# A change to a kernel

A Trainium2 kernel in Tile for eight cores. Each change is traced through the code before it is run; then its result is given, and at the end why.

## The inputs

From the reference program:

~~~python
D_MODEL = 1024
BATCH = 1
SEQ = 1024
DEPTH = 1
CHUNK = 64
MEM_LEN = 256
CONV_DIM = D_MODEL
CONV_WIDTH = 3
SB_HEADS = 16
SB_HEAD_DIM = 64
SB_DIM = SB_HEADS * SB_HEAD_DIM
SB_BLOCK = 128
X_HEADS = 4
X_HEAD_DIM = 256
X_DIM = X_HEADS * X_HEAD_DIM
N_BRANCH = 3
D_FF = 4 * D_MODEL
EPS = 1e-6
IN_SPLITS = [CONV_DIM, CONV_DIM, CONV_DIM, SB_DIM, SB_DIM, SB_DIM, X_DIM, N_BRANCH * D_MODEL]
IN_COLS = int(sum(IN_SPLITS))
kernel_name = "hybrid_conv_stickbreaking_memxattn_block"
_drawn_inputs = setup_float32
def setup_float32(seed: int = 0) -> dict:
    key = jax.random.key(0)
    ks = jax.random.split(key, 20)
    f32 = jnp.float32
    def nrm(k, shape, fan_in):
        return jax.random.normal(k, shape, f32) * (fan_in ** -0.5)
    def gain(k, shape):
        return 1.0 + 0.02 * jax.random.normal(k, shape, f32)
    L = DEPTH
    return {
        "x": jax.random.normal(ks[0], (BATCH, SEQ, D_MODEL), f32),
        "mem": jax.random.normal(ks[1], (BATCH, MEM_LEN, D_MODEL), f32),
        "g_mix": gain(ks[2], (L, D_MODEL)),
        "g_mem": gain(ks[3], (L, D_MODEL)),
        "w_in": nrm(ks[4], (L, D_MODEL, IN_COLS), D_MODEL),
        "conv_w": nrm(ks[5], (L, CONV_WIDTH, CONV_DIM), CONV_WIDTH),
        "w_conv_out": nrm(ks[6], (L, CONV_DIM, D_MODEL), CONV_DIM),
        "w_sb_out": nrm(ks[7], (L, SB_DIM, D_MODEL), SB_DIM),
        "q_norm_g": gain(ks[8], (L, X_HEAD_DIM)),
        "k_norm_g": gain(ks[9], (L, X_HEAD_DIM)),
        "w_mem_kv": nrm(ks[10], (L, D_MODEL, 2 * X_DIM), D_MODEL),
        "w_x_out": nrm(ks[11], (L, X_DIM, D_MODEL), X_DIM),
        "w_out": nrm(ks[12], (L, D_MODEL, D_MODEL), D_MODEL),
        "g_mlp": gain(ks[13], (L, D_MODEL)),
        "w_up": nrm(ks[14], (L, D_MODEL, D_FF), D_MODEL),
        "w_down": nrm(ks[15], (L, D_FF, D_MODEL), D_FF),
    }
def setup_float32(seed=0):
    import zlib
    import numpy as np
    out = dict(_drawn_inputs(seed))
    spreads = {}
    factors = {'g_mix': 2.896, 'g_mem': 8.0, 'q_norm_g': 8.0, 'k_norm_g': 8.0, 'g_mlp': 12.154}
    for name, (base, spread) in spreads.items():
        noise = np.random.default_rng([zlib.crc32(name.encode()), seed]).standard_normal(out[name].shape)
        drawn = base * np.exp(spread * noise) if base else spread * noise
        out[name] = __import__('jax').numpy.asarray(drawn.astype(out[name].dtype))
    for name, factor in factors.items():
        out[name] = (out[name] * factor).astype(out[name].dtype)
    return out
def setup_inputs():
    return {k: jnp.asarray(v).astype(jnp.bfloat16) for k, v in setup_float32(0).items()}
~~~

## The kernel

This version passes the check below.

~~~python
import concourse.bass as bass
import concourse.tile as tile
from concourse import mybir
from concourse.libnrt import ArmIdentity
from concourse.masks import make_identity
from concourse.replica_groups import get_dma_mask_from_physical
BF = mybir.dt.bfloat16
F16 = mybir.dt.float16
F32 = mybir.dt.float32
ACT = mybir.ActivationFunctionType
ALU = mybir.AluOpType
AX = mybir.AxisListType
GROUPS = [list(range(8))]
EPS = 1e-6
ZMAX = 44.0
NBIG = 15
NBIG2 = 3
FILL = [(1, 1), (1, 1), (2, 1), (2, 1), (1, 1), (1, 1)] + [(2, 1)] * 8
def input_shard_spec():
    eight = ("core_a", "core_b", "hbm")
    return {
        "w_mem_kv": (None, None, eight),
        "conv_w": (None, None, eight),
    }
def kernel(tc, ins, outs):
    nc = tc.nc
    ENG = mybir.EngineType
    with tc.manual_schedule(engines={ENG.PE, ENG.Activation, ENG.DVE, ENG.Pool, ENG.SP}):
        _kernel(tc, nc, ins, outs)
def _kernel(tc, nc, ins, outs):
    x = ins["x"][0]
    mem = ins["mem"][0]
    w_in = ins["w_in"][0]
    out = outs[0][0]
    chain = []
    def after(d, first):
        tc.add_manual_dep(
            d.ins, first.ins.name,
            mybir.DependencyInfo(mybir.DependencyClass.Sync, mybir.DependencyReason.DATA),
            reason="pace the loads",
        )
    pace = [3]
    def load(depth=0, **dma):
        d = nc.sync.dma_start(**dma)
        depth = depth or pace[0]
        if len(chain) >= depth:
            after(d, chain[-depth])
        chain.append(d)
    with (
        tc.tile_pool(name="const", bufs=1) as const,
        tc.tile_pool(name="keep", bufs=1) as keep,
        tc.tile_pool(name="wbig", bufs=NBIG) as wbig,
    ):
        psum_cm = tc.tile_pool(name="psum", bufs=1, space=bass.MemoryType.PSUM)
        psum = psum_cm.__enter__()
        def ps(name, shape=(128, 512), dt=F32, tag="ps", bufs=3):
            return psum.tile(list(shape), dt, tag=tag, name=name, bufs=bufs)
        def slot(name, pool=wbig):
            return pool.tile([128, 4096], BF, tag="w", name=name)
        def whalf(t, src, h):
            src = src.rearrange("(k p) n -> p k n", p=128)
            v = t[:].rearrange("p (k n) -> p k n", k=4)
            for q in range(2):
                load(out=v[:, 2 * q : 2 * q + 2, :], in_=src[:, 4 * h + 2 * q : 4 * h + 2 * q + 2, :])
            return v
        def wdown(t, i, h):
            src = ins["w_down"][0][:, 256 * i : 256 * i + 256].rearrange("(k p) n -> p k n", p=128)
            v = t[:].rearrange("p (k n) -> p k n", k=16)
            for q in range(2):
                load(out=v[:, 8 * q : 8 * q + 8, :], in_=src[:, 16 * h + 8 * q : 16 * h + 8 * q + 8, :])
            return v
        kvall = slot("kvall")[:].rearrange("p (r f) -> p r f", r=8)
        wt = {}
        wt["w_x_out"] = [slot(f"w_x_out{h}") for h in range(2)]
        hT = [slot(f"hT{h}")[:].rearrange("p (r k t) -> p r k t", r=8, k=4) for h in range(2)]
        for nm in ("w_conv_out", "w_sb_out", "w_out"):
            wt[nm] = [slot(f"{nm}{h}") for h in range(2)]
        pa_cm = tc.tile_pool(name="pha", bufs=1)
        pa = pa_cm.__enter__()
        p0_cm = tc.tile_pool(name="p0", bufs=1)
        p0 = p0_cm.__enter__()
        warm = p0.tile([128, 512], BF, name="warm")
        nc.vector.memset(warm[:], 0.0)
        pwarm = ps("pwarm")
        def spin(n):
            for _ in range(n):
                nc.tensor.matmul(pwarm[:], warm[:, 0:128], warm[:], start=True, stop=True)
        memt = [p0.tile([128, 1024], BF, name=f"memt{i}") for i in range(2)]
        nc.scalar.dma_start(out=memt[0][:], in_=mem[0:128, :])
        vga = const.tile([16, 128], BF, name="vga")
        nc.scalar.dma_start(out=vga[0:8, :], in_=ins["g_mix"].rearrange("o (k p) -> (o k) p", p=128))
        nc.scalar.preload_act_table_set("natural_log_exp_and_others")
        sp_id = nc.sync.partition_id()
        xown = p0.tile([128, 1024], BF, name="xown")
        load(out=xown[:], in_=x[bass.ds(sp_id * 128, 128), :])
        load(out=memt[1][:], in_=mem[128:256, :])
        wkv = p0.tile([128, 8, 256], BF, name="wkv")
        load(out=wkv[:], in_=ins["w_mem_kv"][0].rearrange("(k p) n -> p k n", p=128))
        wg = {}
        def load_win(name, group):
            t = pa.tile([128, 8, 128], BF, tag="win", name="w_" + name, bufs=7)
            load(
                out=t[:],
                in_=w_in[:, bass.ds(sp_id * 128 + group * 1024, 128)].rearrange("(k p) n -> p k n", p=128),
            )
            wg[name] = t
        load_win("q", 3)
        load_win("k", 4)
        first_k = chain[-1]
        load_win("v", 5)
        ident = const.tile([128, 128], BF, name="ident")
        make_identity(nc, ident[:])
        nc.gpsimd.dma_start(out=vga[8:16, :], in_=ins["g_mem"].rearrange("o (k p) -> (o k) p", p=128))
        vec = const.tile([15, 128], BF, name="vec")
        nc.gpsimd.dma_start(out=vec[8:10, :], in_=ins["q_norm_g"].rearrange("o (k p) -> (o k) p", p=128))
        nc.gpsimd.dma_start(out=vec[10:12, :], in_=ins["k_norm_g"].rearrange("o (k p) -> (o k) p", p=128))
        nc.gpsimd.dma_start(out=vec[0:8, :], in_=ins["g_mlp"].rearrange("o (k p) -> (o k) p", p=128))
        nc.gpsimd.dma_start(out=vec[12:15, :], in_=ins["conv_w"][0])
        epsc = const.tile([128, 1], F32, name="epsc")
        nc.vector.memset(epsc[:], EPS)
        onesb = const.tile([128, 1], BF, name="onesb")
        nc.vector.memset(onesb[:], 1.0)
        tri = const.tile([128, 128], F16, name="tri")
        ones = const.tile([128, 128], F16, name="ones")
        msk = const.tile([128, 128], F32, name="msk")
        nc.vector.memset(ones[:], -1.0)
        nc.vector.memset(msk[:], ZMAX)
        gmix = const.tile([128, 16], F32, name="gmix")
        vcol = const.tile([128, 15], F32, name="vcol")
        gqk = const.tile([128, 2], F32, name="gqk")
        def rstd_of(pool, ss, n, width, name):
            r = pool.tile([128, width], F32, tag="rstd", name=name, bufs=4)
            nc.scalar.activation(out=r[:], in_=ss, func=ACT.Ln, scale=1.0 / n, bias=epsc[:])
            nc.scalar.activation(out=r[:], in_=r[:], func=ACT.Exp, scale=-0.5)
            return r
        ox = keep.tile([128, 8, 128], BF, name="ox")
        xoT = keep.tile([128, 8, 128], BF, name="xoT")
        mg = keep.tile([128, 8, 128], F32, name="mg")
        names = ("h0", "h1", "kv", "q", "g2", "u", "g0", "g1", "s")
        recv = {n: keep.tile([128, 8, 128], BF, name="recv_" + n)[:] for n in names[3:]}
        recv["kv"] = kvall
        for h in range(2):
            recv[f"h{h}"] = hT[h].rearrange("p r k t -> p r (k t)")
        qT = pa.tile([128, 1024], BF, name="qT")
        kT = pa.tile([128, 1024], BF, name="kT")
        vt = pa.tile([128, 8, 128], BF, name="vt")
        pay = pa.tile([128, 512], BF, name="pay")
        cc_cm = tc.collective(
            replica_groups=GROUPS, shared_outs=[recv[n] for n in names], sems=len(names), stream="a"
        )
        cc = cc_cm.__enter__()
        def exchange(n, src, **how):
            sem = cc.sems[names.index(n)]
            inc = cc.remote_dma_broadcast_einops(recv[n], src, remote_sem=sem, **how)
            cc.wait_inc(sem, inc, acquire=[recv[n]])
        def a2a(n, src):
            exchange(n, src[:], rearrange="R P S F -> S P R F")
        spin(7)
        pga = ps("pga", (128, 16), BF)
        nc.tensor.transpose(pga[:], vga[:], ident[0:16, 0:16])
        def stats(src, ss):
            junk = p0.tile([128, 1024], BF, tag="junk", name="junk", bufs=1)
            nc.scalar.activation(out=junk[:], in_=src[:], func=ACT.Square, accum_out=ss)
        def transp(src, dst, g, ks=range(8)):
            pt = ps("pt", (128, 8, 128), BF, tag="z", bufs=2)
            for i, k in enumerate(ks):
                nc.tensor.transpose(pt[:, i, :], src[:, k * 128 : k * 128 + 128], ident[:])
            n = len(ks)
            if g is None:
                nc.scalar.activation(out=dst, in_=pt[:, 0:n, :], func=ACT.Copy)
            else:
                return nc.vector.tensor_tensor(
                    out=dst, in0=pt[:, 0:n, :], in1=g.unsqueeze(2).to_broadcast([128, n, 128]), op=ALU.mult
                )
        memT = p0.tile([128, 8, 256], BF, name="memT")
        mss = p0.tile([128, 2], F32, name="mss")
        oss = p0.tile([128, 2], F32, name="oss")
        orst = p0.tile([128, 1], F32, name="orst")
        ajunk = p0.tile([128, 1024], BF, name="ajunk")
        cut = 640
        nc.scalar.activation(out=ajunk[:, 0:cut], in_=xown[:, 0:cut], func=ACT.Square, accum_out=oss[:, 0:1])
        nc.vector.scalar_tensor_tensor(
            out=ajunk[:, cut:1024], in0=xown[:, cut:1024], scalar=1.0, in1=xown[:, cut:1024],
            op0=ALU.mult, op1=ALU.mult, accum_out=oss[:, 1:2],
        )
        nc.vector.tensor_scalar(
            out=oss[:, 1:2], in0=oss[:, 1:2], scalar1=1.0 / 1024, scalar2=EPS, op0=ALU.mult, op1=ALU.add
        )
        nc.vector.tensor_copy(out=gmix[:], in_=pga[:])
        nc.scalar.activation(out=orst[:], in_=oss[:, 0:1], func=ACT.Ln, scale=1.0 / 1024, bias=oss[:, 1:2])
        nc.scalar.activation(out=orst[:], in_=orst[:], func=ACT.Exp, scale=-0.5)
        hn = [p0.tile([128, 512], BF, name=f"hn{h}") for h in range(2)]
        hown = p0.tile([128, 8, 128], BF, name="hown")
        spin(3)
        for h in range(2):
            nc.vector.tensor_scalar(
                out=hn[h][:], in0=xown[:, 512 * h : 512 * h + 512], scalar1=orst[:], scalar2=None, op0=ALU.mult
            )
        for h in range(2):
            pt = ps("pt", (128, 4, 128), BF, tag="z", bufs=2)
            for k in range(4):
                nc.tensor.transpose(pt[:, k, :], hn[h][:, k * 128 : k * 128 + 128], ident[:])
            n = 4 if h else 2
            nc.vector.tensor_tensor(
                out=hown[:, 4 * h : 4 * h + n, :], in0=pt[:, 0:n, :],
                in1=gmix[:, 4 * h : 4 * h + n].unsqueeze(2).to_broadcast([128, n, 128]), op=ALU.mult,
            )
            for k in range(n, 4):
                nc.scalar.activation(out=hown[:, k, :], in_=pt[:, k, :], func=ACT.Copy, scale=gmix[:, k : k + 1])
            exchange(
                f"h{h}", hown[:, 4 * h : 4 * h + 4, :].rearrange("p k t -> p (k t)"), repeat="R P F -> S P R F"
            )
        nc.gpsimd.affine_select(
            out=tri[:], in_=ones[:], compare_op=ALU.is_ge, fill=0.0, base=0,
            pattern=[[-1, 128]], channel_multiplier=1,
        )
        nc.gpsimd.affine_select(
            out=msk[:], in_=msk[:], compare_op=ALU.is_gt, fill=-30000.0, base=0,
            pattern=[[1, 128]], channel_multiplier=-1,
        )
        load_win("xq", 6)
        load_win("g2", 9)
        W = {}
        W["w_x_out"] = [whalf(wt["w_x_out"][h], ins["w_x_out"][0], h) for h in range(2)]
        for nm, g in (("ch", 0), ("cc", 2), ("cb", 1), ("g0", 7), ("g1", 8)):
            load_win(nm, g)
        for nm in ("w_conv_out", "w_sb_out", "w_out"):
            W[nm] = [whalf(wt[nm][h], ins[nm][0], h) for h in range(2)]
        def wup_half(i, h, pool=wbig):
            return whalf(slot(f"wup{i}_{h}", pool), ins["w_up"][0][:, i * 1024 : i * 1024 + 1024], h)
        pace[0] = 2
        wup = [[wup_half(i, h) for h in range(2)] for i in range(4)]
        wdn = [[wdown(slot("wdn0_0"), 0, 0)], [], [], []]
        for i in range(2):
            t = transp(memt[i], memT[:, :, i * 128 : i * 128 + 128], gmix[:, 8:16])
            if i == 0:
                after(first_k, t)
            stats(memt[i], mss[:, i : i + 1])
        rm = rstd_of(p0, mss[:], 1024, 2, "rm")
        pv = ps("pv", (128, 15), BF)
        nc.tensor.transpose(pv[:, 0:15], vec[:], ident[0:15, 0:15])
        nc.vector.tensor_copy(out=vcol[:], in_=pv[:, 0:15])
        nc.vector.scalar_tensor_tensor(
            out=gqk[:], in0=vcol[:, 8:10], scalar=1.0 / 16.0, in1=vcol[:, 10:12], op0=ALU.mult, op1=ALU.mult
        )
        pk = ps("pk", (128, 2, 256))
        buf = p0.tile([128, 2, 512], BF, name="buf")
        kvf = p0.tile([128, 2, 256], F32, name="kvf")
        kss = p0.tile([128, 2], F32, name="kss")
        kj = p0.tile([128, 256], BF, name="kj")
        for i in range(2):
            for k in range(8):
                nc.tensor.matmul(
                    pk[:, i, :], memT[:, k, i * 128 : i * 128 + 128], wkv[:, k, :], start=(k == 0), stop=(k == 7)
                )
        for i in range(2):
            nc.vector.tensor_scalar(
                out=kvf[:, i, :], in0=pk[:, i, :], scalar1=rm[:, i : i + 1], scalar2=None, op0=ALU.mult
            )
            nc.scalar.activation(out=kj[:], in_=kvf[:, i, :], func=ACT.Square, accum_out=kss[:, i : i + 1])
        nc.gpsimd.tensor_copy(out=buf[:, 1, :], in_=kvf[:].rearrange("p a b -> p (a b)"))
        rk = rstd_of(p0, kss[:], 256, 2, "rk")
        kn = p0.tile([128, 2, 256], BF, name="kn")
        for i in range(2):
            nc.vector.tensor_scalar(
                out=kn[:, i, :], in0=kvf[:, i, :], scalar1=rk[:, i : i + 1], scalar2=None, op0=ALU.mult
            )
        dv_id = nc.vector.partition_id()
        def kv_tail():
            pkt = ps("pkt", (128, 2, 256), BF)
            for i in range(2):
                for d in range(2):
                    nc.tensor.transpose(pkt[:, d, i * 128 : i * 128 + 128], kn[:, i, d * 128 : d * 128 + 128], ident[:])
            for d in range(2):
                nc.vector.tensor_scalar(
                    out=buf[:, 0, d * 256 : d * 256 + 256], in0=pkt[:, d, :], scalar1=gqk[:, d : d + 1],
                    scalar2=None, op0=ALU.mult,
                )
            nc.vector.tensor_copy(
                out=pay[:], in_=buf[:].rearrange("p a b -> p (a b)")[:, bass.ds((dv_id // 4) * 512, 512)]
            )
            exchange("kv", pay[:], repeat="R P F -> S P R F")
        def proj(name, j, done, p=None):
            p = p or ps("p_" + name)
            def part(a):
                for k in range(4):
                    nc.tensor.matmul(
                        p[:].rearrange("p (r t) -> p r t", r=4), wg[name][:, 4 * a + k, :],
                        hT[a][:, 4 * j : 4 * j + 4, k, :], start=(a + k == 0), stop=(a + k == 4),
                    )
            part(0)
            yield
            part(1)
            done(p)
            yield
        def q_proj(j):
            def q_done(p):
                nc.scalar.activation(out=qT[:, j * 512 : j * 512 + 512], in_=p[:], func=ACT.Copy, scale=0.125)
            yield from proj("q", j, q_done)
        def qkv(j):
            c = slice(j * 512, j * 512 + 512)
            move = (lambda o, i: nc.scalar.activation(out=o, in_=i, func=ACT.Copy)) if j == 0 else (
                lambda o, i: nc.vector.tensor_copy(out=o, in_=i))
            def k_done(p):
                nc.vector.tensor_copy(out=kT[:, c], in_=p[:])
            yield from proj("k", j, k_done)
            p = ps("p_v", (128, 4, 128))
            for i in range(4):
                tt = 4 * j + i
                for k in range(8):
                    nc.tensor.matmul(
                        p[:, i, :], hT[k // 4][:, tt, k % 4, :], wg["v"][:, k, :], start=(k == 0), stop=(k == 7)
                    )
                if i % 2:
                    if i == 3:
                        move(vt[:, 4 * j : 4 * j + 4, :], p[:])
                    yield
        def run(g, n=10**6):
            for _ in range(n):
                if next(g, 0) == 0:
                    return
        Q = [q_proj(j) for j in range(2)]
        run(Q[0], 1)
        run(Q[1], 1)
        transp(xown, xoT[:], None)
        run(Q[0])
        run(Q[1])
        kv_tail()
        run(qkv(0))
        p0_cm.__exit__(None, None, None)
        p1_cm = tc.tile_pool(name="p1", bufs=1, reuse_waits="tile")
        p1 = p1_cm.__enter__()
        def snd(name):
            return p1.tile([128, 8, 128], BF, tag="snd", name=name, bufs=4)
        def half(t, j):
            return t[:, 4 * j : 4 * j + 4, :].rearrange("p a b -> p (a b)")
        def xq_work():
            qxT = snd("qxT")
            for j in range(2):
                def done(p, j=j):
                    nc.vector.tensor_copy(out=half(qxT, j), in_=p[:])
                yield from proj("xq", j, done)
            a2a("q", qxT)
        def conv_work():
            cp = p1.tile([128, 1026], BF, name="cp")
            nc.gpsimd.memset(cp[:, 0:2], 0.0)
            uT = snd("uT")
            for j in range(2):
                lo = j * 512
                ch = p1.tile([128, 512], F32, tag="cv", name="ch", bufs=3)
                acc = p1.tile([128, 512], F32, tag="cv", name="acc", bufs=3)
                def h_done(p):
                    nc.scalar.activation(out=ch[:], in_=p[:], func=ACT.Copy)
                def c_done(p):
                    own = cp[:, lo + 2 : lo + 514]
                    nc.vector.tensor_tensor(out=own, in0=p[:], in1=ch[:], op=ALU.mult)
                    nc.gpsimd.tensor_scalar(
                        out=acc[:], in0=own, scalar1=vcol[:, 14:15], scalar2=None, op0=ALU.mult
                    )
                def b_done(p):
                    for w in (1, 0):
                        nc.vector.scalar_tensor_tensor(
                            out=acc[:], in0=cp[:, lo + w : lo + w + 512], scalar=vcol[:, 12 + w : 13 + w], in1=acc[:],
                            op0=ALU.mult, op1=ALU.add,
                        )
                    nc.vector.tensor_tensor(out=half(uT, j), in0=p[:], in1=acc[:], op=ALU.mult)
                yield from proj("ch", j, h_done)
                yield from proj("cc", j, c_done)
                yield from proj("cb", j, b_done)
            a2a("u", uT)
        def cross_work():
            qx = recv["q"]
            qsq = p1.tile([128, 8, 128], BF, tag="a", name="qsq", bufs=3)
            nc.gpsimd.tensor_tensor(out=qsq[:], in0=qx, in1=qx, op=ALU.mult)
            yield
            yield
            pss = ps("pss", (128, 4))
            for h in range(4):
                for d in range(2):
                    nc.tensor.matmul(pss[:, h : h + 1], qsq[:, 2 * h + d, :], onesb[:], start=(d == 0), stop=(d == 1))
            rq = rstd_of(p1, pss[:], 256, 4, "rq")
            mx = p1.tile([128, 4], F32, name="mx")
            den = p1.tile([128, 4], F32, name="den")
            nm = p1.tile([128, 4], F32, name="nm")
            pr = p1.tile([128, 4, 256], BF, name="pr")
            for hh in range(2):
                h2s = slice(2 * hh, 2 * hh + 2)
                p = ps("psc", (128, 2, 256))
                for i in range(2):
                    h = 2 * hh + i
                    for d in range(2):
                        nc.tensor.matmul(
                            p[:, i, :], qx[:, 2 * h + d, :], kvall[:, h, d * 256 : d * 256 + 256],
                            start=(d == 0), stop=(d == 1),
                        )
                nc.vector.tensor_reduce(out=mx[:, h2s], in_=p[:], axis=AX.X, op=ALU.max)
                nc.vector.scalar_tensor_tensor(
                    out=nm[:, h2s], in0=mx[:, h2s], scalar=-1.0, in1=rq[:, h2s], op0=ALU.mult, op1=ALU.mult
                )
                yield
                for i in range(2):
                    h = 2 * hh + i
                    nc.scalar.activation(
                        out=pr[:, h, :], in_=p[:, i, :], func=ACT.Exp, bias=nm[:, h : h + 1], scale=rq[:, h : h + 1],
                        accum_out=den[:, h : h + 1],
                    )
                yield
            yield
            rden = p1.tile([128, 4], F32, name="rden")
            nc.vector.reciprocal(out=rden[:], in_=den[:])
            for h in range(4):
                nc.gpsimd.tensor_scalar(
                    out=pr[:, h, :], in0=pr[:, h, :], scalar1=rden[:, h : h + 1], scalar2=None, op0=ALU.mult
                )
            yield
            yield
            yield
            ppt = ps("ppt", (128, 8, 128), BF)
            for h in range(4):
                for m in range(2):
                    nc.tensor.transpose(ppt[:, 2 * h + m, :], pr[:, h, m * 128 : m * 128 + 128], ident[:])
            prT = p1.tile([128, 8, 128], BF, name="prT")
            nc.vector.tensor_copy(out=prT[:], in_=ppt[:])
            yield
            yield
            for hf in range(2):
                p = ps("pox", (128, 4, 128))
                for c in range(4):
                    h, d = 2 * hf + c // 2, c % 2
                    for m in range(2):
                        nc.tensor.matmul(
                            p[:, c, :], kvall[:, 4 + h, m * 256 + d * 128 : m * 256 + d * 128 + 128],
                            prT[:, 2 * h + m, :], start=(m == 0), stop=(m == 1),
                        )
                nc.vector.tensor_copy(out=ox[:, 4 * hf : 4 * hf + 4, :], in_=p[:])
                yield
        soon = []
        def later(*steps):
            soon.append(list(steps))
        def tick():
            for steps in list(soon):
                steps.pop(0)()
                if not steps:
                    soon.remove(steps)
        def gate_work(n):
            gT = snd("gT" + n)
            for j in range(2):
                def done(p, j=j):
                    t = p1.tile([128, 512], F32, tag="cv", name="gf", bufs=3)
                    nc.vector.tensor_scalar(out=t[:], in0=p[:], scalar1=-ZMAX, scalar2=None, op0=ALU.max)
                    steps = [
                        lambda: nc.scalar.activation(out=t[:], in_=t[:], func=ACT.Exp, scale=-1.0),
                        lambda: nc.scalar.activation(out=t[:], in_=t[:], func=ACT.Ln, bias=1.0),
                        lambda: nc.scalar.activation(out=half(gT, j), in_=t[:], func=ACT.Exp, scale=-1.0),
                    ]
                    later(*steps, *([lambda: a2a(n, gT)] if j else []))
                yield from proj(n, j, done)
        def mm_T(w, rhs, tile, hf, ks, cs=range(4)):
            for c in cs:
                col = (4 * hf + c) * 128
                for k in ks:
                    nc.tensor.matmul(
                        tile[:, c, :], w[k // 4][:, k % 4, col : col + 128], rhs[:, k, :],
                        start=(k == 0 and c == 0), stop=(k == 7), skip_group_check=True,
                    )
        def branch(i, bank, pool):
            w, rhs, g = (("w_x_out", ox, "g2"), ("w_conv_out", recv["u"], "g0"), ("w_sb_out", recv["s"], "g1"))[i]
            for hf in range(2):
                p = bank("py")
                for c in (0, 2):
                    mm_T(W[w], rhs, p, hf, range(8), range(c, c + 2))
                    if c == 0:
                        yield
                hs = slice(4 * hf, 4 * hf + 4)
                if i == 0:
                    nc.vector.tensor_tensor(out=mg[:, hs, :], in0=p[:], in1=recv[g][:, hs, :], op=ALU.mult)
                else:
                    t = pool.tile([128, 4, 128], F32, tag="cv", name="mt", bufs=3)
                    nc.vector.tensor_tensor(out=t[:], in0=p[:], in1=recv[g][:, hs, :], op=ALU.mult)
                    nc.vector.tensor_tensor(
                        out=(mg if i == 1 else mgb)[:, hs, :], in0=t[:], in1=mg[:, hs, :], op=ALU.add
                    )
                yield
        def ps_bank(name):
            return ps(name, (128, 4, 128))
        oT = snd("oT")
        units = [(0, b) for b in (3, 2, 1, 0)] + [(1, b) for b in range(7, -1, -1)]
        st = {}
        acc_s = {0: None, 1: None}
        po = {}
        def s1(n):
            j, b = units[n]
            c0 = max(0, 128 * b - 512 * j)
            z = ps("z", (128, 2, 512), tag="z", bufs=2)
            for h in range(2):
                nc.tensor.matmul(
                    z[:, h, c0:512], kT[64 * h : 64 * h + 64, b * 128 : b * 128 + 128],
                    qT[64 * h : 64 * h + 64, j * 512 + c0 : j * 512 + 512],
                    start=True, stop=False, skip_group_check=True,
                )
            cc0 = c0
            if 128 * b >= 512 * j:
                zd = z[:, :, c0 : c0 + 128]
                nc.vector.tensor_tensor(
                    out=zd, in0=zd, in1=msk[:].unsqueeze(1).to_broadcast([128, 2, 128]), op=ALU.min
                )
                cc0 = c0 + 128
            if cc0 < 512:
                zr = z[:, :, cc0:512]
                nc.vector.tensor_scalar(out=zr, in0=zr, scalar1=ZMAX, scalar2=None, op0=ALU.min)
            e = p1.tile([128, 2, 512], F32, tag="e", name="e", bufs=1)
            nc.scalar.activation(out=e[:, :, c0:512], in_=z[:, :, c0:512], func=ACT.Exp)
            st[n] = (z, e, c0)
        def s1b(n):
            z, e, c0 = st[n]
            s = p1.tile([128, 2, 512], F16, tag="s", name="s", bufs=3)
            nc.scalar.activation(out=s[:, :, c0:512], in_=e[:, :, c0:512], func=ACT.Ln, bias=1.0)
            st[n] = (z, s, c0)
        def s2(n):
            j, b = units[n]
            z, s, c0 = st[n]
            prev = acc_s[j]
            for h in range(2):
                nc.tensor.matmul(
                    z[:, h, c0:512], tri[:], s[:, h, c0:512], start=False, stop=prev is None, skip_group_check=True
                )
            if prev is not None:
                old, o0 = prev
                for h in range(2):
                    nc.tensor.matmul(
                        z[:, h, o0:512], ones[:], old[:, h, o0:512], start=False, stop=True, skip_group_check=True
                    )
            if b > 0:
                if prev is None:
                    acc_s[j] = (s, c0)
                else:
                    new = p1.tile([128, 2, 512], F16, tag="sps", name="sps", bufs=2)
                    nc.vector.tensor_tensor(
                        out=new[:, :, o0:512], in0=old[:, :, o0:512], in1=s[:, :, o0:512], op=ALU.add
                    )
                    if c0 < o0:
                        nc.vector.tensor_copy(out=new[:, :, c0:o0], in_=s[:, :, c0:o0])
                    acc_s[j] = (new, c0)
            a = p1.tile([128, 2, 512], BF, tag="a", name="a", bufs=3)
            nc.scalar.activation(out=a[:, :, c0:512], in_=z[:, :, c0:512], func=ACT.Exp)
            st[n] = (a, c0)
        def s3(n):
            j, b = units[n]
            a, c0 = st.pop(n)
            first = j not in po
            if first:
                po[j] = ps("po", tag="o", bufs=1)
            for h in range(2):
                nc.tensor.matmul(
                    po[j][64 * h : 64 * h + 64, c0:512], vt[:, b, 64 * h : 64 * h + 64], a[:, h, c0:512],
                    start=first, stop=b == 0, skip_group_check=True,
                )
            if b == 0:
                nc.scalar.activation(out=half(oT, j), in_=po[j][:], func=ACT.Copy)
        def fillers():
            yield from qkv(1)
            yield from xq_work()
            C = conv_work()
            for _ in range(6):
                next(C)
                yield
            X = cross_work()
            def rest():
                yield from C
                yield from gate_work("g2")
                yield from gate_work("g0")
                yield from gate_work("g1")
            R = rest()
            while next(X, 0) is None:
                next(R, 0)
                yield
            yield from branch(0, ps_bank, p1)
            yield from R
        def ticking(g):
            for _ in g:
                tick()
                yield
        F = ticking(fillers())
        N = len(units)
        for n in range(N + 2):
            if n < N:
                s1(n)
            run(F, FILL[n][0])
            if 1 <= n <= N:
                s2(n - 1)
            if n < N:
                s1b(n)
            run(F, FILL[n][1])
            if n >= 2:
                s3(n - 2)
        a2a("s", oT)
        run(F)
        run(ticking(branch(1, ps_bank, p1)))
        cc_cm.__exit__(None, None, None)
        p1_cm.__exit__(None, None, None)
        pa_cm.__exit__(None, None, None)
        psum_cm.__exit__(None, None, None)
        psum_cm = tc.tile_pool(name="psumb", bufs=1, space=bass.MemoryType.PSUM, reuse_waits="tile")
        psum = psum_cm.__enter__()
        with (
            tc.tile_pool(name="phb", bufs=1, reuse_waits="tile") as pb,
            tc.tile_pool(name="wbig2", bufs=NBIG2, reuse_waits="tile") as wbig2,
        ):
            pace[0] = 3
            order = [(0, 1), (1, 0), (1, 1), (2, 0), (2, 1), (3, 0), (3, 1)]
            for n, (i, h) in enumerate(order):
                wdn[i].append(wdown(slot(f"wdn{i}_{h}", wbig2 if n < NBIG2 else wbig), i, h))
            def bank(name):
                return ps(name, (128, 4, 128), tag="b", bufs=6)
            mgb = pb.tile([128, 8, 128], BF, name="mgb")
            run(branch(2, bank, pb))
            x2 = pb.tile([128, 8, 128], BF, name="x2")
            h2 = pb.tile([128, 8, 128], BF, name="h2")
            xsq = pb.tile([128, 8, 128], BF, name="xsq")
            xg = pb.tile([128, 8, 128], BF, name="xg")
            nc.vector.tensor_tensor(
                out=xg[:], in0=xoT[:], in1=vcol[:, 0:8].unsqueeze(2).to_broadcast([128, 8, 128]), op=ALU.mult
            )
            late = []
            def x2_done(p, hf):
                for c in range(4):
                    k = 4 * hf + c
                    nc.vector.scalar_tensor_tensor(
                        out=h2[:, k, :], in0=p[:, c, :], scalar=vcol[:, k : k + 1], in1=xg[:, k, :],
                        op0=ALU.mult, op1=ALU.add,
                    )
                late.append((p, hf))
            px = [bank("px0"), bank("px1")]
            for hf in range(2):
                mm_T(W["w_out"], mgb, px[hf], hf, range(4))
            for hf in range(2):
                mm_T(W["w_out"], mgb, px[hf], hf, range(4, 8))
                x2_done(px[hf], hf)
            for p, hf in late:
                hs = slice(4 * hf, 4 * hf + 4)
                nc.vector.tensor_tensor(out=x2[:, hs, :], in0=p[:], in1=xoT[:, hs, :], op=ALU.add)
            nc.gpsimd.tensor_tensor(out=xsq[:], in0=x2[:], in1=x2[:], op=ALU.mult)
            aT = pb.tile([128, 32, 128], BF, name="aT")
            def up_done(i):
                def done(p, hf):
                    r = pb.tile([128, 4, 128], F32, tag="relu", name="relu", bufs=2)
                    nc.scalar.activation(out=r[:], in_=p[:], func=ACT.Relu)
                    nc.vector.tensor_tensor(
                        out=aT[:, 8 * i + 4 * hf : 8 * i + 4 * hf + 4, :], in0=r[:], in1=p[:], op=ALU.mult
                    )
                return done
            pu = [bank("pu0"), bank("pu1")]
            for hf in range(2):
                mm_T(wup[0], h2, pu[hf], hf, range(4))
            for hf in range(2):
                mm_T(wup[0], h2, pu[hf], hf, range(4, 8))
                up_done(0)(pu[hf], hf)
            for i in range(1, 4):
                for hf in range(2):
                    p = bank("pu")
                    mm_T(wup[i], h2, p, hf, range(8))
                    up_done(i)(p, hf)
            pms = ps("pms", (128, 1), tag="t", bufs=2)
            for k in range(8):
                nc.tensor.matmul(pms[:], xsq[:, k, :], onesb[:], start=(k == 0), stop=(k == 7))
            r2 = pb.tile([128, 1], F32, name="r2")
            nc.vector.tensor_scalar(out=r2[:], in0=pms[:], scalar1=1.0 / 1024, scalar2=EPS, op0=ALU.mult, op1=ALU.add)
            nc.vector.reciprocal(out=r2[:], in_=r2[:])
            x2t = pb.tile([128, 1024], BF, name="x2t")
            pxt = ps("px2t", (128, 8, 128), BF, tag="t", bufs=2)
            for k in range(8):
                nc.tensor.transpose(pxt[:, k, :], x2[:, k, :], ident[:])
            nc.vector.tensor_copy(out=x2t[:], in_=pxt[:].rearrange("p a b -> p (a b)"))
            ev = [slot(f"every{c}") for c in range(2)]
            for t in ev:
                nc.gpsimd.memset(t[:], 0.0)
            every = [ev[c // 2][:, (c % 2) * 2048 : (c % 2) * 2048 + 2048].rearrange("p (r f) -> p r f", r=8) for c in range(4)]
            with tc.collective(
                replica_groups=GROUPS, shared_outs=[e for e in every], sems=4, stream="b"
            ) as oc:
                arms = {a.logical: a for a in (ArmIdentity(k, n=128) for k in range(128))}
                for c in range(4):
                    cs = slice(256 * c, 256 * c + 256)
                    p = ps("pdn", (128, 256), tag="b", bufs=6)
                    for k in range(32):
                        nc.tensor.matmul(p[:], aT[:, k, :], wdn[c][k // 16][:, k % 16, :], start=(k == 0), stop=(k == 31))
                    mine = pb.tile([128, 256], BF, tag="mine", name="mine", bufs=4)
                    nc.vector.scalar_tensor_tensor(
                        out=mine[:], in0=p[:], scalar=r2[:], in1=x2t[:, cs], op0=ALU.mult, op1=ALU.add
                    )
                    for arm in tc.SwitchCoreId([mybir.EngineType.Pool], n=128):
                        rank = arm.logical % 8
                        first = arms[arm.logical - rank]
                        masks = [
                            get_dma_mask_from_physical(arms[first.logical + r].pa.phys, first.pa.phys)
                            for r in range(8)
                        ]
                        oc.remote_dma(
                            every[c][:, rank, :], mine[:], remote_sem=oc.sems[c], pid=first.pa.pnc,
                            routing_id=first.pa.rid, dma_engine_mask=masks[rank],
                        )
                        if rank == 0:
                            oc.wait_inc(oc.sems[c], sum(m.bit_count() for m in masks), acquire=[every[c]])
                    nc.sync.dma_start(out=out.rearrange("(r p) f -> p r f", p=128)[:, :, cs], in_=every[c])
        psum_cm.__exit__(None, None, None)
~~~

## The check

Each version is built for the chip and then run in the instruction-level simulator with its race detector on. The run must end, and the outputs must be finite and agree with the reference within bounds. A version can fail by a data race, a semaphore race, a deadlock, NaN or inf, wrong values, a read of memory that it has not written, or a refusal by the build. The simulator fills memory that was never written with NaN and refuses most reads of bytes that still belong to an earlier tile. Tile gives a tile its slot at its first write; tiles of one tag take their slots in the order in which the code first writes them, while other ready work may be reordered; a deadlock over slots is found when the kernel is built.

## Change 1, to the kernel above

~~~diff
--- before.py
+++ after.py
@@ -161,8 +161,8 @@
         def stats(src, ss):
             junk = p0.tile([128, 1024], BF, tag="junk", name="junk", bufs=1)
             nc.scalar.activation(out=junk[:], in_=src[:], func=ACT.Square, accum_out=ss)
-        def transp(src, dst, g, ks=range(8)):
-            pt = ps("pt", (128, 8, 128), BF, tag="z", bufs=2)
+        def transp(src, dst, g, ks=range(8), tag="z"):
+            pt = ps("pt", (128, 8, 128), BF, tag=tag, bufs=2 if tag == "z" else 3)
             for i, k in enumerate(ks):
                 nc.tensor.transpose(pt[:, i, :], src[:, k * 128 : k * 128 + 128], ident[:])
             n = len(ks)
@@ -200,13 +200,18 @@
             pt = ps("pt", (128, 4, 128), BF, tag="z", bufs=2)
             for k in range(4):
                 nc.tensor.transpose(pt[:, k, :], hn[h][:, k * 128 : k * 128 + 128], ident[:])
-            n = 4 if h else 2
-            nc.vector.tensor_tensor(
-                out=hown[:, 4 * h : 4 * h + n, :], in0=pt[:, 0:n, :],
-                in1=gmix[:, 4 * h : 4 * h + n].unsqueeze(2).to_broadcast([128, n, 128]), op=ALU.mult,
-            )
-            for k in range(n, 4):
-                nc.scalar.activation(out=hown[:, k, :], in_=pt[:, k, :], func=ACT.Copy, scale=gmix[:, k : k + 1])
+            if h == 0:
+                nc.vector.tensor_tensor(
+                    out=hown[:, 0:4, :], in0=pt[:], in1=gmix[:, 0:4].unsqueeze(2).to_broadcast([128, 4, 128]),
+                    op=ALU.mult,
+                )
+                for i in range(2):
+                    stats(memt[i], mss[:, i : i + 1])
+            else:
+                for k in range(4):
+                    nc.scalar.activation(
+                        out=hown[:, 4 + k, :], in_=pt[:, k, :], func=ACT.Copy, scale=gmix[:, 4 + k : 5 + k]
+                    )
             exchange(
                 f"h{h}", hown[:, 4 * h : 4 * h + 4, :].rearrange("p k t -> p (k t)"), repeat="R P F -> S P R F"
             )
@@ -232,10 +237,8 @@
         wup = [[wup_half(i, h) for h in range(2)] for i in range(4)]
         wdn = [[wdown(slot("wdn0_0"), 0, 0)], [], [], []]
         for i in range(2):
-            t = transp(memt[i], memT[:, :, i * 128 : i * 128 + 128], gmix[:, 8:16])
-            if i == 0:
-                after(first_k, t)
-            stats(memt[i], mss[:, i : i + 1])
+            t = transp(memt[i], memT[:, :, i * 128 : i * 128 + 128], gmix[:, 8:16], tag="z" if i else "ps")
+        after(first_k, t)
         rm = rstd_of(p0, mss[:], 1024, 2, "rm")
         pv = ps("pv", (128, 15), BF)
         nc.tensor.transpose(pv[:, 0:15], vec[:], ident[0:15, 0:15])
@@ -334,6 +337,14 @@
             return p1.tile([128, 8, 128], BF, tag="snd", name=name, bufs=4)
         def half(t, j):
             return t[:, 4 * j : 4 * j + 4, :].rearrange("p a b -> p (a b)")
+        soon = []
+        def later(*steps):
+            soon.append(list(steps))
+        def tick():
+            for steps in list(soon):
+                steps.pop(0)()
+                if not steps:
+                    soon.remove(steps)
         def xq_work():
             qxT = snd("qxT")
             for j in range(2):
@@ -351,23 +362,25 @@
                 acc = p1.tile([128, 512], F32, tag="cv", name="acc", bufs=3)
                 def h_done(p):
                     nc.scalar.activation(out=ch[:], in_=p[:], func=ACT.Copy)
+                def b_done(p):
+                    nc.scalar.activation(out=half(uT, j), in_=p[:], func=ACT.Copy)
                 def c_done(p):
                     own = cp[:, lo + 2 : lo + 514]
                     nc.vector.tensor_tensor(out=own, in0=p[:], in1=ch[:], op=ALU.mult)
                     nc.gpsimd.tensor_scalar(
                         out=acc[:], in0=own, scalar1=vcol[:, 14:15], scalar2=None, op0=ALU.mult
                     )
-                def b_done(p):
+                def taps(j=j, lo=lo, acc=acc):
                     for w in (1, 0):
                         nc.vector.scalar_tensor_tensor(
                             out=acc[:], in0=cp[:, lo + w : lo + w + 512], scalar=vcol[:, 12 + w : 13 + w], in1=acc[:],
                             op0=ALU.mult, op1=ALU.add,
                         )
-                    nc.vector.tensor_tensor(out=half(uT, j), in0=p[:], in1=acc[:], op=ALU.mult)
+                    nc.vector.tensor_tensor(out=half(uT, j), in0=half(uT, j), in1=acc[:], op=ALU.mult)
                 yield from proj("ch", j, h_done)
+                yield from proj("cb", j, b_done)
                 yield from proj("cc", j, c_done)
-                yield from proj("cb", j, b_done)
-            a2a("u", uT)
+                later(lambda: None, taps, *([lambda: a2a("u", uT)] if j else []))
         def cross_work():
             qx = recv["q"]
             qsq = p1.tile([128, 8, 128], BF, tag="a", name="qsq", bufs=3)
@@ -434,14 +447,6 @@
                         )
                 nc.vector.tensor_copy(out=ox[:, 4 * hf : 4 * hf + 4, :], in_=p[:])
                 yield
-        soon = []
-        def later(*steps):
-            soon.append(list(steps))
-        def tick():
-            for steps in list(soon):
-                steps.pop(0)()
-                if not steps:
-                    soon.remove(steps)
         def gate_work(n):
             gT = snd("gT" + n)
             for j in range(2):
~~~

### Trace

1. Hunks in order.
   - (a) `transp` gains `tag="z"` and picks `bufs=2 if tag == "z" else 3`. It touches PSUM tags "z" and "ps".
   - (b) In the `h` loop, h=0 scales all four blocks on VectorE and then runs both `stats(memt[i], ...)`. h=1 scales blocks 4 to 7 on ScalarE. This touches `hown`, `mss`, `junk` and `pt`.
   - (c) The `memt` loop drops `stats`, puts i=0 in tag "ps", and moves `after(first_k, t)` behind the loop.
   - (d) `soon`, `later` and `tick` are defined earlier; their second copy is removed.
   - (e) In `conv_work`, `b_done` copies the cb projection into `uT`, the order becomes ch, cb, cc, and the taps, the product and `a2a("u", uT)` go through `later`. This touches `uT` (tag snd), `acc` and `ch` (tag cv), `cp` and semaphore "u".

2. Hunk (a): does a `pt` fit a "ps" slot? Its shape (128, 8, 128) in BF is 8·128·2 = 2048 bytes, one bank, equal to the default (128, 512) F32. The tag is asked for 3 bufs both in `ps` and here. The banks come to 3 for ps, 2·2 for z ([2,512] F32) and 1 for o, which is 8. The call for `xown` keeps "z". No growth.

3. First writes of "ps" in phase 0 up to `kv_tail`, with the slots numbered as if in rotation: `pwarm` 0, `pga` 1, `pt`(memt0) 2, `pv` 0, `pk` 1, `p_q`(0) 2, `p_q`(1) 0, `pkt` 1. Does any tile need a release that is traced later?
   - `pv` needs the last spin, `spin(3)`, which is earlier.
   - `pk` needs the `gmix` copy, which is earlier.
   - `p_q`(0) needs the VectorE multiply of memt0, and `p_q`(1) needs `vcol`'s copy; both are earlier.
   - `pkt` needs both `kvf` reads of `pk`, traced before `run(Q[0], 1)`.

   Every release precedes its taker. In "z", the pt of h0 and of h1 fill both slots, and memt1's takes one once the `hown` reads of h0 finish. The following z user is the `xown` transpose, which needs the ScalarE reads of h1, also earlier.

4. Hunk (b): are the operands written and legal? `mss`, `memt`, `gmix` and `stats` all stand above the loop. `hown[:, 0:4, :]`, `pt[:]` and the broadcast of `gmix[:, 0:4]` are all [128, 4, 128]. VectorE has one tensor input from PSUM (`pt`), as the Trainium skill's PSUM access rules allow, and one from SBUF, both starting at partition 0. At h=1, `scale=gmix[:, 4 + k : 5 + k]` with k = 0..3 covers columns 4 to 7 and writes blocks 4 to 7, so the gain index matches the block. h0 covers 0 to 3, so all eight blocks have a writer before their `exchange`. The old `n` is not read afterwards. The inner `i` and `k` loops do not alter `h`.

5. ScalarE order is now `orst`, both Squares, four Copies. The second Square waits for memt[1]. Could that load wait for ScalarE? `load(out=memt[1][:] ...)` is SP's second load and only paces on `chain`; it stands before `first_k`. The two Squares share `junk` with one buf; the writers are ordered on one engine and nobody reads it. `mss` is read by `rm` after both. No cycle appears.

6. Hunk (c): `first_k` now waits for the multiply of memt1 instead of memt0. What does that multiply need? It needs `ident` (Pool), `gmix` (vga loads on ScalarE and Pool queues), the memt[1] load, and a z slot from the h0 scaling. From SP it needs only xown and memt[1], both issued before `first_k`. The VectorE and TensorE work in front (hn, the h0/h1 transposes, memt0) also needs nothing behind `first_k`. wkv and q are issued before it; v, xq and the large weights are held behind it, and their first readers come later. The edge to a later-traced instruction existed already; its new target adds only the memt[1] chain. The wait ends. After the loop `t` is the i=1 instruction, which `transp` returns because `g` is not None.

7. Hunk (d): the name scopes. `later` is used in `conv_work` and `gate_work`, `tick` in `ticking`, all from this one `soon` list. No second list remains.

8. Hunk (e), late binding. `b_done` and `c_done` use `j`, `lo`, `ch` and `acc` of the enclosing generator; they run inside `yield from` of the same trip, so the values are current. `taps` runs in a later trip but binds `j=j, lo=lo, acc=acc`; `cp`, `uT` and `vcol` do not change. The appended lambda for `a2a` captures `uT`, which is single.

9. The ticks. Six `next(C)` cover ch, cb, cc of j=0 (two yields each). The seventh advance, now through `R`, calls `later(None, taps)` and emits ch of j=1; that tick drops the empty step, and the eighth's tick emits taps 0. At the thirteenth, `later(None, taps, a2a)` is entered and g2 part 0 follows. The 14th tick emits taps 1, the 15th `a2a("u")`. So taps come after the c_done that writes `cp` and `acc`, and after the b_done that writes `half(uT, j)`. Multiplication is commutative with the old formula; the cb factor now passes one bf16 rounding, which is small beside other bf16 tensors on this path.

10. Does the delayed read of `cp` meet newer data? taps 0 reads columns 1..512 and 0..511. c_done of j=1 writes 514..1025. Disjoint. taps 1 reads 513..1024 and 512..1023, written by both halves before it. Columns 0 and 1 have the memset.

11. Slots of tag "cv", 3 bufs, by first write: ch0 A, acc0 B, ch1 C, acc1 A (after c_done 0 read ch0), gf g2/0 B, gf g2/1 C, gf g0/0 A. Is gf g2/0 traced before taps 0 frees B? gf g2/0 is written at advance 14, taps 0 came at tick 8. gf g0/0 falls at advance 18 and needs acc1, whose last read is at tick 14. ch1 is released by c_done 1 at advance 12. So no slot waits on a later instruction.

12. Tag "snd", 4 bufs. `uT` is now first written in b_done at the fourth conv advance instead of the sixth. oT's first write is s3(3) in trip n=5, after FILL totals of 2+2+3+3+2+2 = 14 advances: 8 for qkv(1) and xq, 6 for conv. The order stays qxT, uT, oT, g2, g0, g1. g0 takes qxT's slot, sent earlier; g1 takes uT's slot, sent at tick 15, while g1's first write comes after advance 22.

13. Exchange "u" and its readers. `branch(1)` reads `recv["u"]` after `run(F)`, well after tick 15, so the acquire precedes it in trace order. The semaphore index by name and the increment are unchanged, and the code is the same on every core. Is a step left in `soon`? The last gate leaves three after its final tick; `branch(1)` has four yields and drains them. taps are long gone.

14. Engine rules for the rest. b_done is a ScalarE Copy from PSUM to bf16 SBUF. The last product has two SBUF inputs, both from partition 0, with output over in0 exactly, so there is no partial overlap. ScalarE waits for the cb matmuls, whose ps slots are freed by earlier reads; trace order stays acyclic.

15. Weighing. No fault was found. The riskiest access is the deferred tap read-modify of `uT` and `acc`; `def taps(j=j, lo=lo, acc=acc)` with the tick count of step 9 closes it. Next is the `first_k` edge, closed by memt[1]'s load standing in front of it. The forecast is a pass.

Verdict before the run: it passes the check (chance of passing: 88 in 100).

### Result

The version passed the check.

## Why change 1 passed

A near version read memory that it had not written, or went out of bounds:

~~~text
concourse.bass_interp.WorkerFailure: Worker process crashed during simulation: 1 (exit code 1), 2 (exit code 1), 3 (exit code 1), 4 (exit code 1), 5 (exit code 1), 6 (exit code 1), 7 (exit code 1), 8 (exit code 1)
Worker 1 raised RuntimeError: Attempt to read data for sbuf tensor cp_564 (id: 94) accessed memory that's partially uninitialized
(The other workers' errors are in this exception's `raised`, and on stderr.)
~~~

From that version to this one:

~~~diff
--- before.py
+++ after.py
@@ -371,5 +371,5 @@
                         out=acc[:], in0=own, scalar1=vcol[:, 14:15], scalar2=None, op0=ALU.mult
                     )
-                def taps():
+                def taps(j=j, lo=lo, acc=acc):
                     for w in (1, 0):
                         nc.vector.scalar_tensor_tensor(
~~~

The riskiest part is the delayed read in `taps`. `later(lambda: None, taps, ...)` only queues it. The seventh conv advance queues it and then enters the j=1 trip, so `lo` becomes 512 and `acc` a new tile before `tick` calls it after the eighth advance.

The header `def taps(j=j, lo=lo, acc=acc)` keeps the first trip's values. The call therefore reads columns 1..512 and 0..511 of `cp`, which the `memset` (0, 1) and the first `c_done` (2..513) have written.

The near version differs only in `def taps():`. The names are then looked up at the call: `cp[:, lo + w : lo + w + 512]` with lo=512, w=1 covers 513..1024. Only 513 is written at that point, since the second `c_done` (514..1025) comes at the twelfth advance. This fits "partially uninitialized" on `cp_564`. The message does not name the instruction, so this first `scalar_tensor_tensor` is the likely one; the new `acc` is unwritten then too.

The deciding rule is one of Python, not of the chip: a closure reads its variables when it is called, while a default argument is evaluated when the function is defined. The check's rule against reading unwritten memory turns it into the message.

The trace in hindsight. The forecast was right. Step 8 decided it ("binds `j=j, lo=lo, acc=acc`"), with the tick counts of step 9 and the column ranges of step 10. The recount agrees: taps 0 at tick 8, taps 1 at tick 14, the send of "u" at tick 15, and 14 filler advances before oT's first write. The run settles the open doubts about the `first_k` edge (step 6), the cv and snd slots (steps 11, 12) and the extra bf16 rounding (step 9), for the simulator only. No step rested on left-out lines.

To carry over. When work inside a loop body is moved into a function called some trips later, list each loop variable and per-trip tile it uses, and check that each is bound at definition. Then compare the columns it reads at the real call with those written by then.
